# A change to a kernel

A Trainium2 kernel in raw Bass. Each change is traced through the code before it is run; then its result is given, and at the end why.

## The inputs

From the reference program:

~~~python
D_MODEL = 1024
BATCH = 1
SEQ = 256
DEPTH = 4
CHUNK = 64
Q_BLOCK = 128
N_MIXERS = 3
N_FOX = (DEPTH + 2) // 3
N_GLA = (DEPTH + 1) // 3
N_HGRN = DEPTH // 3
EPS = 1e-6
FOX_HEADS = 16
FOX_HEAD_DIM = D_MODEL // FOX_HEADS
FOX_IN = 4 * D_MODEL + FOX_HEADS
GLA_HEADS = 4
GLA_DK = D_MODEL // 2 // GLA_HEADS
GLA_DV = D_MODEL // GLA_HEADS
GLA_RANK = 16
GLA_TAU = 16.0
GLA_IN = 2 * GLA_HEADS * GLA_DK + 2 * D_MODEL + GLA_RANK
HGRN_EXPAND = 128
HGRN_HEADS = D_MODEL // HGRN_EXPAND
HGRN_DV = D_MODEL // HGRN_HEADS
HGRN_IN = 4 * D_MODEL
PEER_HEADS = 8
PEER_NKEYS = 128
PEER_EXPERTS = PEER_NKEYS * PEER_NKEYS
PEER_DQ = 256
PEER_TOPK = 16
PEER_TOKEN_BLOCK = 128
kernel_name = "hybrid_fox_gla_hgrn2_peer_trunk"
_drawn_inputs = setup_inputs
def setup_inputs(seed: int = 0) -> dict:
    key = jax.random.key(seed)
    ks = jax.random.split(key, 24)
    nrm = jax.random.normal
    D = D_MODEL
    f32 = jnp.float32
    return {
        "x": nrm(ks[0], (BATCH, SEQ, D), f32),
        "norm_mix": 1.0 + 0.05 * nrm(ks[1], (DEPTH, D), f32),
        "norm_ffn": 1.0 + 0.05 * nrm(ks[2], (DEPTH, D), f32),
        "fox_w_in": nrm(ks[3], (N_FOX, D, FOX_IN), f32) * D ** -0.5,
        "fox_b_f": 2.0 + 0.5 * nrm(ks[4], (N_FOX, FOX_HEADS), f32),
        "fox_q_gain": 1.0 + 0.05 * nrm(ks[5], (N_FOX, FOX_HEAD_DIM), f32),
        "fox_k_gain": 1.0 + 0.05 * nrm(ks[6], (N_FOX, FOX_HEAD_DIM), f32),
        "fox_w_out": nrm(ks[7], (N_FOX, D, D), f32) * D ** -0.5,
        "gla_w_in": nrm(ks[8], (N_GLA, D, GLA_IN), f32) * D ** -0.5,
        "gla_w_up": nrm(ks[9], (N_GLA, GLA_RANK, GLA_HEADS * GLA_DK), f32) * GLA_RANK ** -0.5,
        "gla_b_alpha": 0.1 * nrm(ks[10], (N_GLA, GLA_HEADS * GLA_DK), f32),
        "gla_out_gain": 1.0 + 0.05 * nrm(ks[11], (N_GLA, GLA_HEADS, GLA_DV), f32),
        "gla_w_out": nrm(ks[12], (N_GLA, D, D), f32) * D ** -0.5,
        "hgrn_w_in": nrm(ks[13], (N_HGRN, D, HGRN_IN), f32) * D ** -0.5,
        "hgrn_lb_logits": 0.5 * nrm(ks[14], (DEPTH, D), f32),
        "hgrn_out_gain": 1.0 + 0.05 * nrm(ks[15], (N_HGRN, HGRN_HEADS, HGRN_DV), f32),
        "hgrn_w_out": nrm(ks[16], (N_HGRN, D, D), f32) * D ** -0.5,
        "peer_w_q": nrm(ks[17], (DEPTH, D, PEER_HEADS * PEER_DQ), f32) * D ** -0.5,
        "peer_sub_keys": nrm(ks[18], (DEPTH, PEER_HEADS, 2, PEER_NKEYS, PEER_DQ // 2), f32) * (PEER_DQ // 2) ** -0.5,
        "peer_u": nrm(ks[19], (DEPTH, PEER_EXPERTS, D), f32) * D ** -0.5,
        "peer_v": nrm(ks[20], (DEPTH, PEER_EXPERTS, D), f32) * (PEER_HEADS * PEER_TOPK) ** -0.5,
    }
def setup_inputs(seed=0):
    import zlib
    import numpy as np
    out = dict(_drawn_inputs(seed))
    spreads = {}
    factors = {'fox_k_gain': 2.739}
    for name, (base, spread) in spreads.items():
        noise = np.random.default_rng([zlib.crc32(name.encode()), seed]).standard_normal(out[name].shape)
        drawn = base * np.exp(spread * noise) if base else spread * noise
        out[name] = __import__('jax').numpy.asarray(drawn.astype(out[name].dtype))
    for name, factor in factors.items():
        out[name] = (out[name] * factor).astype(out[name].dtype)
    return out
~~~

## The kernel

This version passes the check below. Parts that the changes do not touch are left out, as marked.

~~~python
from contextlib import ExitStack
import numpy as np
import concourse.bass as bass
from concourse import mybir
ALU = mybir.AluOpType
ACT = mybir.ActivationFunctionType
F32 = mybir.dt.float32
F32R = mybir.dt.float32r
U32 = mybir.dt.uint32
BF16 = mybir.dt.bfloat16
F16 = mybir.dt.float16
AX = mybir.AxisListType
P = 128
D = 1024
SEQ = 256
TT = SEQ // P
DC = D // P
# ... lines 18 to 23 left out
PH, NK, TOPK = 8, 128, 16
GATE_SCALE = 2.0 ** 14
NCH = NK
HALF = NCH // 2
# ... lines 28 to 31 left out
RAW, HI, LO = 4, 4, 2
# ... lines 33 to 37 left out
V_BANKS = (0, 2, 1, 3)
# ... lines 39 to 45 left out
QUERY_BANKS = (4, 5, 7)
SUMMED = 2 * PH - 2
KIND = ["fox", "gla", "hgrn", "fox"]
GROUPS = {"fox": 4, "gla": 3, "hgrn": 4}
# ... lines 50 to 56 left out
class Plan:
    def __init__(self):
        self.layers = []
        n = ev = tq = gu = fox = pw = 0
        for l, kind in enumerate(KIND):
# ... lines 62 to 71 left out
            n += NCH
            L["v"] = n
            n += NCH
# ... lines 75 to 79 left out
            else:
                L["masks"] = [(L["out"] + 1 + tt) % HI for tt in range(TT)]
                L["banks"] = CORE_BANKS[kind]
# ... lines 83 to 87 left out
GATE_AT = (GROUPS["fox"] - 1) * DC
PIECES = 2 * DC
PRM = {}
# ... lines 91 to 119 left out
def build(nc, stream, x, prm_d, wup_d, sk_d, out):
    N = PLAN.slabs
    with ExitStack() as ctx:
# ... lines 123 to 127 left out
        xx = sb("xx", [P, DC, 2, SEQ], F32R)
        xhi, xlo = xx[:, :, 0, :], xx[:, :, 1, :]
        big = sb("big", [P, NCH * SEQ])
        raw = sb("raw", [P, RAW, D])
        hi = sb("hi", [P, HI, D], F32R)
        lo = sb("lo", [P, LO, D], F32R)
# ... lines 134 to 151 left out
        ps = ctx.enter_context(nc.psum_tensor("ps", [P, 8, 512], F32))
        s_raw = [sem(f"s_raw{i}") for i in range(RAW)]
        s_hi, s_lo, s_used = sem("s_hi"), sem("s_lo"), sem("s_used")
# ... lines 155 to 178 left out
        s_xfree = sem("s_xfree")
        s_uc, s_uh = sem("s_uc"), sem("s_uh")
        s_whi, s_wlo = sem("s_whi"), sem("s_wlo")
# ... lines 182 to 252 left out
        def log_gate(L, h, tt=None):
            return xx[:, h] if tt is None else xx[:, h, :, tt * P:(tt + 1) * P]
        def early_heads(L):
            return HEADS[L["kind"]] * len(EARLY) // DC
        def chunk(j):
            return H[:, j, :] if isinstance(j, int) else H[:, bass.ds(j, 1), :].rearrange("p c t -> p (c t)")
        @block.sync
        def _(sp):
# ... lines 261 to 264 left out
            def load(n, s):
                sp.wait_ge(s_lo, n - RAW + 1)
                sp.dma_start(raw[:, s, :], stream[bass.ds(n, 1)].rearrange("o p c -> p (o c)")
                             if not isinstance(n, int) else stream[n]).then_inc(s_raw[s], 16)
# ... lines 269 to 279 left out
            def load_half_columns(n0):
                for j in range(DC):
                    n, nh, c = n0 + j, j // 4, 2 * (j % 4)
                    sp.wait_ge(s_lo, n - RAW + 1)
                    sp.dma_start(raw[:, n % RAW, :].rearrange("p (c w) -> p c w", c=2),
                                 stream[n0 + c:n0 + c + 2, :, nh * 512:(nh + 1) * 512].rearrange("c p w -> p c w")
                                 ).then_inc(s_raw[n % RAW], 16)
            def load_values_last(n0):
                for j in range(2 * DC):
                    n = n0 + j
                    sp.wait_ge(s_lo, n - RAW + 1)
                    sp.dma_start(raw[:, n % RAW, :], stream[n0 + (j + DC) % (2 * DC)]).then_inc(s_raw[n % RAW], 16)
            at = RAW
            for L in PLAN.layers:
                if L["kind"] == "fox":
                    n0 = L["in"] + GATE_AT
                    load_run(at, n0)
                    load_half_columns(n0)
                    at = n0 + DC
                else:
                    n0 = L["in"] + (GROUPS[L["kind"]] - 2) * DC
                    load_run(at, n0)
                    load_values_last(n0)
                    at = n0 + 2 * DC
            load_run(at, N)
            for i in range(4):
                tt, w = i % 2, slice(i // 2 * 512, (i // 2 + 1) * 512)
# ... lines 307 to 310 left out
        def _(pool):
# ... lines 312 to 318 left out
            nc.gpsimd.affine_select(out=ident[:], in_=ident[:], compare_op=ALU.not_equal, fill=1.0,
                                    base=0, pattern=[[-1, P]], channel_multiplier=1).then_inc(s_const, 1)
# ... lines 321 to 325 left out
            link(nc.gpsimd.affine_select(out=BIG0[:, 0:P], in_=BIG0[:, 0:P], compare_op=ALU.is_ge, fill=0.0,
                                         base=0, pattern=[[1, P]], channel_multiplier=-1))
            link(nc.gpsimd.tensor_copy(nur[:], BIG0[:, 0:P]))
            link(nc.gpsimd.iota(BIG0[:, P:P + 2 * TOPK], pattern=[[1, TOPK], [0, 2]], base=0, channel_multiplier=0,
                                allow_small_or_imprecise_dtypes=True))
            link(nc.gpsimd.tensor_copy(iap[:].rearrange("p a b -> p (a b)"), BIG0[:, P:P + 2 * TOPK]))
            link(nc.gpsimd.iota(BIG0[:, 0:P], pattern=[[1, P]], base=0, channel_multiplier=0,
# ... lines 333 to 335 left out
            link(nc.gpsimd.affine_select(out=maskb[:], in_=maskb[:], compare_op=ALU.is_ge, fill=NEG,
                                         base=0, pattern=[[-1, P]], channel_multiplier=1))
            nc.gpsimd.memset(sm[:, 59:60], 0.0).then_inc(s_const, 1)
            def keep(ap, pattern, base, cm):
                link(nc.gpsimd.affine_select(out=ap, in_=ap, compare_op=ALU.is_ge, fill=0.0,
                                             base=base, pattern=pattern, channel_multiplier=cm))
            norms = [0]
            def norm_power(out_, in_):
                norms[0] += 1
                pool.wait_ge(s_ss, norms[0])
                nc.gpsimd.tensor_tensor(out_, in_, minus_half.broadcast_to([P, in_.shape[1]]), ALU.pow).then_inc(s_sq, 1)
            def split_first(n0):
                for n in (n0, n0 + 1):
                    if n:
                        pool.wait_ge(s_lo, n)
                    pool.wait_ge(s_hi, n + 1)
                    if n >= LO:
                        pool.wait_ge(s_used, n - LO + 1)
                    nc.gpsimd.tensor_tensor(lo[:, n % LO, :], raw[:, n % RAW, :], hi[:, n % HI, :],
                                            ALU.subtract).then_inc(s_lo, 1)
# ... lines 356 to 365 left out
            def linear_constants():
# ... lines 367 to 387 left out
                link(nc.gpsimd.affine_select(out=MK[:, 7, :], in_=MK[:, 7, :], compare_op=ALU.not_equal,
                                             fill=1.0, base=0, pattern=[[-1, P]], channel_multiplier=1))
            for L in PLAN.layers:
# ... lines 391 to 393 left out
                if l:
                    pool.wait_ge(s_wlo, NCH * l)
# ... lines 396 to 410 left out
                else:
                    for tt in range(TT):
                        pool.wait_ge(s_used, L["out"] - 2 + tt)
                        nc.gpsimd.tensor_copy(hi[:, L["masks"][tt], :].rearrange("p (l t) -> p l t", t=P),
# ... lines 415 to 421 left out
        def _(act):
# ... lines 423 to 427 left out
            def round_slab(n, base):
                k = base % RAW
                act.wait_ge(s_raw[k], landed(n, base))
                if not (isinstance(n, int) and n < HI):
                    act.wait_ge(s_used, n - HI + 1)
                nc.scalar.copy(hi[:, base % HI, :], raw[:, k, :]).then_inc(s_hi, 1)
            def landed(n, base):
                return 16 * (n // RAW + 1) if isinstance(n, int) else (n + (RAW - base % RAW)) * (16 // RAW)
            def transposed(tau, gain, chunks=range(DC)):
                for c in chunks:
                    act.wait_ge(s_tp, DC * tau + (c | 1) + 1)
                    nc.scalar.activation(xhi[:, c, :], ps[:, c // 2, (c % 2) * SEQ:(c % 2 + 1) * SEQ], ACT.Copy,
                                         scale=1.0 if gain is None else prm[:, gain + c:gain + c + 1]
# ... lines 441 to 447 left out
            def evacuate(L, g):
# ... lines 449 to 456 left out
                for tt in (1, 0) if L["kind"] == "fox" and g == 2 else (0, 1):
                    for nh in range(2):
                        nc.scalar.activation(PR[:, tt, g * D + nh * 512:g * D + (nh + 1) * 512],
                                             ps[:, BANKS[g % 2] + 2 * tt + nh, :], fn,
                                             scale=MIX_SCALE[:, tt:tt + 1]).then_inc(s_ev, 1)
            def project_in(L):
                G = GROUPS[L["kind"]]
# ... lines 464 to 484 left out
            def evacuate_values(L, tt):
                g = GROUPS[L["kind"]] - 1
                act.wait_ge(s_used, L["in"] + DC * (g + 1))
                for nh in range(2):
                    nc.scalar.activation(PR[:, tt, g * D + nh * 512:g * D + (nh + 1) * 512],
                                         ps[:, BANKS[g % 2] + 2 * tt + nh, :], ACT.Copy,
# ... lines 491 to 575 left out
            def linear(L):
                kind, H_ = L["kind"], HEADS[L["kind"]]
                dv = D // H_
                banks = L["banks"]
                U = 2 * H_
                for u in range(U + 2):
                    if u == U + 1:
                        transposed(3 * L["l"] + 1, PRM[kind + "_gain"], EARLY)
                    if u < U:
# ... lines 585 to 588 left out
                        nc.scalar.activation(EB[:, u % 2].rearrange("p l t -> p (l t)"),
                                             ps[:, banks["decays"]:banks["decays"] + 2, :].rearrange("p b c -> p (b c)"),
# ... lines 591 to 597 left out
                    if u >= 2 and u % 2 == 0:
                        h = u // 2 - 1
                        act.wait_ge(s_gs, L["gu"] + u)
                        nc.scalar.copy(CS[:, h % 2, :], ps[:, banks["cross"], (h % 2) * P:(h % 2 + 1) * P]).then_inc(s_gc, 1)
                    if u >= 2:
# ... lines 603 to 605 left out
                        o = ps[:, banks["values"], (w % 2) * 256:(w % 2) * 256 + dv]
# ... lines 607 to 610 left out
            for L in PLAN.layers:
# ... lines 612 to 647 left out
                n0 = L["u"]
                for q in range(4):
                    act.wait_ge(s_xt, DC * l + 2 * q + 2)
                    nc.scalar.copy(xhi[:, 2 * q:2 * q + 2, :], XT[:, 2 * q:2 * q + 2, :]).then_inc(s_nhi, 1)
# ... lines 652 to 655 left out
                def u_steps(j0, j1):
                    with act.Fori(j0 // 4, j1 // 4) as i:
                        for s in range(4):
                            round_slab(i * 4 + (n0 + s + 2), n0 + s + 2)
# ... lines 660 to 665 left out
                for j in range(EXP_AT - 4, EXP_AT):
                    round_slab(n0 + j + 2, n0 + j + 2)
                    if j == EXP_AT - 1:
                        round_slab(n0 + j + 3, n0 + j + 3)
                    if j % 2:
                        u_pair(j // 4, j % 4)
                round_slab(n0 + EXP_AT + 3, n0 + EXP_AT + 3)
# ... lines 673 to 676 left out
                for j in range(EXP_AT, HALF):
                    if j >= EXP_AT + 2:
                        round_slab(n0 + j + 2, n0 + j + 2)
# ... lines 680 to 682 left out
                def sum_of(b):
                    return H[:, NCH - 4 + 2 * b:NCH - 2 + 2 * b, :]
# ... lines 685 to 687 left out
                def gelu_sums(i, b):
                    act.wait_ge(s_uh, i * 2 + (HALF // 2 * (l - 1) + b + 1))
                    nc.scalar.activation(H[:, bass.ds(i * 4 + 2 * b, 2), :].rearrange("p c t -> p (c t)"),
                                         sum_of(b).rearrange("p c t -> p (c t)"), ACT.Gelu).then_inc(s_cev, 1)
                def sum_step(i, s, first=False):
                    round_slab(i * 4 + (n0 + s + 2), n0 + s + 2)
# ... lines 694 to 702 left out
                with act.Fori(HALF // 4 + 1, NCH // 4 - 1) as i:
                    for s in range(4):
                        sum_step(i, s)
                for s in range(3):
                    sum_step(NCH // 4 - 1, s)
                round_slab(L["v"] + 1, L["v"] + 1)
                n0 = L["v"]
                def round_w(j, s, wait=True):
                    if wait:
                        act.wait_ge(s_used, j + (n0 - 3))
                    nc.scalar.copy(xhi[:, s, :], chunk(j)).then_inc(s_whi, 1)
                for half in range(2):
                    j0 = half * HALF
                    act.wait_ge(s_hm, GL * l + 2 + (half + 1) * GB)
                    for s in range(2):
                        if half == 0:
                            act.wait_ge(s_xfree, 2 * l + s + 1)
                        round_w(j0 + s, s, wait=half == 1)
                    if half == 0:
                        gelu_sums(NCH // 4 - 1, 0)
                        corrections(NCH // 4 - 1, 1)
                    def v_step(i, s, k):
                        n = k + (n0 + j0 + 2)
                        if not isinstance(i, int) or n < N:
                            round_slab(n, n0 + s + 2)
                        if not isinstance(i, int) or i == 0 or s < 2:
                            round_w(k + (j0 + 2), (s + 2) % 4, wait=not (isinstance(i, int) and half == 0 and k < 2))
                        if half == 0 and isinstance(i, int) and i == 0 and s == 0:
                            gelu_sums(NCH // 4 - 1, 1)
                    steps(act, HALF, v_step, first=True)
        @block.vector
        def _(dve):
# ... lines 735 to 743 left out
            def split_slab(n, base):
                dve.wait_ge(s_hi, n + 1)
                if not (isinstance(n, int) and n < LO):
                    dve.wait_ge(s_used, n - LO + 1)
                nc.vector.tensor_tensor(lo[:, base % LO, :], raw[:, base % RAW, :], hi[:, base % HI, :],
                                        ALU.subtract).then_inc(s_lo, 1)
            def transposed(tau, gain, chunks=range(DC)):
                for c in chunks:
                    dve.wait_ge(s_xhi, DC * tau + (c | 1) + 1)
                    nc.vector.scalar_tensor_tensor(
                        out=xlo[:, c, :], in0=ps[:, c // 2, (c % 2) * SEQ:(c % 2 + 1) * SEQ],
                        scalar=1.0 if gain is None else prm[:, gain + c:gain + c + 1], in1=xhi[:, c, :],
                        op0=ALU.mult, op1=ALU.subtract).then_inc(s_xlo, 1)
            def mean_squares(out_, in_, n):
                nc.vector.tensor_scalar(out_, in_, 1.0 / n, EPS, ALU.mult, ALU.add).then_inc(s_ss, 1)
                ab["sq"] += 1
                return ab["sq"]
            def residual(r, n, banks):
                for i in range(4):
                    nh, tt = divmod(i, 2)
# ... lines 764 to 767 left out
                    w = resid[:, tt, nh * 512:(nh + 1) * 512]
                    nc.vector.tensor_tensor(w, ps[:, banks[2 * tt + nh], :], w, ALU.add).then_inc(s_res, 1)
# ... lines 770 to 779 left out
            def scale_rows(stage, bank):
                dve.wait_ge(s_rr, ab["rr"])
                link(nc.vector.tensor_copy(RB[stage], ps[:, bank, 0:SEQ]))
# ... lines 783 to 791 left out
            def scaled_low(l, q):
                dve.wait_ge(s_nhi, 4 * l + q + 1)
                w = slice(2 * q, 2 * q + 2)
                nc.vector.tensor_tensor(xlo[:, w, :], XT[:, w, :], xhi[:, w, :], ALU.subtract).then_inc(s_nlo, 1)
# ... lines 796 to 854 left out
            def fox_core(L):
# ... lines 856 to 864 left out
                sig = lambda half: PR[:, :, 3 * D + half * 512:3 * D + (half + 1) * 512]
                def gate_out_of_psum(half):
                    dve.wait_ge(s_used, gate_slab + 4 * (half + 1))
                    for tt in range(TT):
                        nc.vector.tensor_scalar(sig(half)[:, tt, :], ps[:, 6 + tt, :], MIX_SCALE[:, tt:tt + 1],
                                                -87.0 if half == 0 else None, ALU.mult,
                                                *((ALU.max,) if half == 0 else ())).then_inc(s_fg, 1)
# ... lines 872 to 996 left out
            def linear_core(L):
                kind, H_ = L["kind"], HEADS[L["kind"]]
                dv = D // H_
                banks = L["banks"]
# ... lines 1001 to 1015 left out
                for u in range(U + 1):
# ... lines 1017 to 1042 left out
                    if u >= 1:
# ... lines 1044 to 1046 left out
                        half = ps[:, banks["scores"][w % 2]:banks["scores"][w % 2] + 2, :].rearrange("p b (l t) -> p b l t", t=P)
# ... lines 1048 to 1053 left out
                        nc.vector.copy_predicated(slots, picked[:, 0:4, :], half[:, 0]).then_inc(s_gm, 1)
                        dve.wait_ge(s_gs, g + 1)
                        dve.wait_ge(s_gm, g + 1)
                        ins = nc.vector.copy_predicated(slots, picked[:, 4:8, :], half[:, 1])
# ... lines 1058 to 1061 left out
                gain, tau = PRM[kind + "_gain"], 3 * L["l"] + 1
                transposed(tau, gain, EARLY[:2])
                dve.wait_ge(s_go, L["gu"] + U)
                late = mean_squares(sm[:, 24 + UA:24 + U], sm[:, 8 + UA:8 + U], dv)
                transposed(tau, gain, EARLY[2:])
# ... lines 1067 to 1070 left out
                transposed(tau, gain, LATE)
# ... lines 1072 to 1168 left out
            def split_w(k, n, s):
                dve.wait_ge(s_whi, n)
                nc.vector.tensor_tensor(xlo[:, s, :], chunk(k), xhi[:, s, :], ALU.subtract).then_inc(s_wlo, 1)
            def pairs(v, n):
# ... lines 1173 to 1175 left out
            def key_one_hots(i, half, at):
                dve.wait_ge(s_g, i + (at + 2))
                nc.vector.tensor_tensor(ohg[:, 1].rearrange("p t (a b) -> p t a b", b=2),
                                        pairs(iota16[:, half * HALF:(half + 1) * HALF], HALF),
                                        of_tokens(e2p, i, HALF), ALU.is_equal).then_inc(s_eq, 1)
            def row_one_hots(i):
                nc.vector.tensor_tensor(oh1[:].rearrange("p t (a b) -> p t a b", b=2), pairs(iota16[:], P),
# ... lines 1183 to 1189 left out
            def weigh(i, half, at):
                dve.wait_ge(s_g, i + (at + 3))
                v = H[:, half * HALF:(half + 1) * HALF, bass.ds(i * TB, TB)]
# ... lines 1193 to 1201 left out
            for L in PLAN.layers:
# ... lines 1203 to 1213 left out
                dve.wait_ge(s_lo, L["small"] + 2)
# ... lines 1215 to 1251 left out
                dve.wait_ge(s_lo, L["wq"] + 2)
# ... lines 1253 to 1264 left out
                        scaled_chunk(l, 2 * k - 13)
                fed, owed = [L["u"]], [0]
                def feed():
                    split_slab(fed[0], fed[0])
                    fed[0] += 1
                def spend(ns):
                    owed[0] += ns
                    while owed[0] >= ROUTE_SHARE and fed[0] <= L["u"] + HALF:
                        owed[0] -= ROUTE_SHARE
                        feed()
                feed()
                for q in range(4):
                    scaled_low(l, q)
                feed()
                for tt in range(TT):
                    route(L, tt, spend)
                while fed[0] < L["u"] + EXP_AT + 2:
                    feed()
                for tt in range(TT):
                    gate(L, tt)
                while fed[0] < L["u"] + PICKS_AT + 2:
                    feed()
                g0 = GL * l
                dve.wait_ge(s_g, g0 + 2)
                gT = ps[:, 7, 0:SEQ].unsqueeze(2).broadcast_to([P, SEQ, 2])
                link(nc.vector.tensor_scalar(gatep[:, 0], gT, GATE_SCALE, None, ALU.mult))
                mark(nc.vector.tensor_copy(e2p[:], ps[:, 6, SEQ:2 * SEQ].unsqueeze(2).broadcast_to([P, SEQ, 2])))
                nc.vector.tensor_copy(e1p[:], ps[:, 6, 0:SEQ].unsqueeze(2).broadcast_to([P, SEQ, 2])).then_inc(s_hm, 1)
                nc.vector.scalar_tensor_tensor(out=gatep[:, 1], in0=gT, scalar=GATE_SCALE, in1=gatep[:, 0],
                                               op0=ALU.mult, op1=ALU.subtract).then_inc(s_hm, 1)
                dve.wait_ge(s_hm, g0 + 2)
                key_one_hots(0, 0, g0)
                feed()
                row_one_hots(0)
                gated(0, 2 * GB * l)
                while fed[0] <= L["u"] + HALF:
                    feed()
                for half in range(2):
                    n0 = (L["u"] + HALF, L["v"])[half]
                    at, eq = g0 + half * GB, 2 * GB * l + half * GB
                    if half == 1:
                        split_w(0, NCH * l + 1, 0)
                    def sums(n, b):
                        dve.wait_ge(s_uc, n)
                        w = H[:, NCH - 4 + b:NCH - 2 + b, :]
                        nc.vector.tensor_tensor(w, ps[:, U_BANKS[b]:U_BANKS[b] + 2, 0:SEQ], w, ALU.add).then_inc(s_uh, 1)
                    def g_step(i, s, k):
                        first, last = isinstance(k, int) and k < 4, isinstance(k, int) and k >= HALF - 4
                        following = (0, 1, at + GB, eq + GB) if last else (i + 1, half, at, eq)
                        more = not (half == 1 and last)
                        split_slab(k + (n0 + 1), n0 + s + 1)
                        if half == 0 and (s == 2 or s == 0 and not first):
                            sums(i * 2 + (HALF // 2 * l + s // 2), 2 - s)
                        if half == 1 and first and s == 0:
                            sums(HALF // 2 * (l + 1), 2)
                        if half == 1 and not (isinstance(k, int) and k == HALF - 1):
                            split_w(k + 1, k + (NCH * l + 2), (s + 1) % 4)
                        if s == 1:
                            if first:
                                dve.wait_ge(s_cev, (1 + HALF) * l + 1 + HALF // 2 * (half + 1))
                            weigh(i, half, at)
                        if more and s == 1:
                            key_one_hots(*following[:3])
                        if more and s == 2:
                            row_one_hots(following[0])
                        if more and s == 3:
                            gated(following[0], following[3])
                    steps(dve, HALF, g_step, first=True)
                n0 = L["v"] + HALF
                dve.wait_ge(s_wlo, NCH * l + HALF)
                split_w(HALF, NCH * l + HALF + 1, 0)
                def v_step(i, s, k):
                    if not (isinstance(k, int) and k == HALF - 1):
                        split_slab(k + (n0 + 1), n0 + s + 1)
                        split_w(k + (HALF + 1), k + (NCH * l + HALF + 2), (s + 1) % 4)
                steps(dve, HALF, v_step)
                residual(2 * l + 2, L["end"], V_BANKS)
        @block.tensor
        def _(pe):
            def product(out_, lh, ll, rh, rl, start, stop):
# ... lines 1345 to 1386 stand in the diff
                ins.then_inc(s_used, 1)
            def last_step(n, c, banks, r=None):
                pe.wait_ge(s_lo, n + 1)
                for i in range(4):
                    nh, tt = divmod(i, 2)
                    t, w = slice(tt * P, (tt + 1) * P), slice(nh * 512, (nh + 1) * 512)
                    ins = product(ps[:, banks[2 * tt + nh], :], xhi[:, c, t], xlo[:, c, t],
                                  hi[:, n % HI, w], lo[:, n % LO, w], False, True)
                    ins.then_inc(s_fin if i < 3 else s_used, 1)
                for q in range(4) if r is not None else ():
                    for tt in range(TT):
                        resid_transposed(r, tt, (2 * q, 2 * q + 1), 2 if q < 2 else 3 if (q, tt) == (2, 0) else 4)
            def resid_transposed(r, tt, chunks, added):
                pe.wait_ge(s_res, 4 * r + added)
                for c in chunks:
                    ins = tile_transposed(c, tt, resid[:, tt, :])
                    if tt == 1:
                        ins.then_inc(s_tp, 1)
            def scale_spread(stage, bank):
                for tt in range(TT):
                    ins = nc.tensor.matmul(ps[:, bank, tt * P:(tt + 1) * P], ones[:].broadcast_to([P, P]),
                                           DG[stage][:, tt, :], start=True, stop=True)
                ins.then_inc(s_rr, 1)
            def tile_transposed(c, tt, rows):
                o = (c % 2) * SEQ + tt * P
                return nc.tensor.transpose(ps[:, c // 2, o:o + P], rows[:, c * P:(c + 1) * P], ident[:])
            def transposed(chunks, src):
                for c in chunks:
                    for tt in range(TT):
                        ins = tile_transposed(c, tt, src(tt))
                    ins.then_inc(s_tp, 1)
            def project_in(L):
                kind, tau = L["kind"], 3 * L["l"]
                for n in range(L["small"], L["in"]):
                    pe.wait_ge(s_xlo, DC * tau + 2)
                    col_step(n, n, ps[:, 0, 0:SEQ], tau)
                for g in range(GROUPS[kind] - (kind == "fox")):
                    if kind == "fox" and g == 2:
                        pe.wait_ge(s_ct, L["fox"] + 1)
                    if g == 1:
                        pe.wait_ge(s_xlo, DC * (tau + 1))
                        if kind == "hgrn":
                            pe.wait_ge(s_lbc, 2)
                        else:
                            pe.wait_ge(s_da, HANDED[L["l"]][0] + 1)
                    if g >= 2:
                        pe.wait_ge(s_ev, L["ev"] + 4 * (g - 1))
                    if g == 2 and kind != "fox":
                        pe.wait_ge(s_tqd, L["tq"] + HEADS[kind] // 2)
                        if kind == "gla":
                            pe.wait_ge(s_tqa, L["tq"] + HEADS[kind] // 2)
                    for c in range(DC):
                        n = L["in"] + g * DC + c
                        row_step(n, n, c, BANKS[g % 2], c == 0, c == DC - 1, tau if g == 0 else None)
                        if kind != "hgrn" and n == L["in"] + 2:
                            pe.wait_ge(s_dg, 2 * L["l"] + 1 - (L["l"] > 2))
                            scale_spread("mix", 1)
                        if kind == "fox":
                            fox_early(L, n - L["in"])
                        else:
                            linear_early(L, n - L["in"])
                        if kind == "hgrn" and n == L["in"]:
                            pe.wait_ge(s_lb, 1)
                            pe.wait_ge(s_xlo, DC * tau + 4)
                            for q in range(DC):
                                ins = nc.tensor.matmul(ps[:, q // 4, (q % 4) * P:(q % 4 + 1) * P],
                                                       lbs[:, q:q + 1].broadcast_to([P, P]), ident[:],
                                                       start=True, stop=True)
                            ins.then_inc(s_lbr, 1)
                        if kind == "gla" and n == L["in"] + 4:
                            pe.wait_ge(s_wup, 16)
                            pe.wait_ge(s_low, 2)
                            pe.wait_ge(s_xlo, DC * (tau + 1))
                            for tt in range(TT):
                                ins = nc.tensor.matmul(ps[:, 2 + tt, :], LOWT[0:GLA_RANK + 1, tt * P:(tt + 1) * P],
                                                       WUP[0:GLA_RANK + 1, :], start=True, stop=True)
                            ins.then_inc(s_z, 1)
            def chunks_transposed(L, banks, at=0):
                for b in banks:
                    for c in (2 * b, 2 * b + 1):
# ... lines 1467 to 1489 left out
            def fox(L):
# ... lines 1491 to 1497 left out
                def gate_piece(p):
                    j, q = divmod(p, 2)
                    n, half, c = gate_slab + j, j // 4, 2 * (j % 4) + q
                    if q == 0:
                        pe.wait_ge(s_lo, n + 1)
                    w = slice(q * 512, (q + 1) * 512)
                    for tt in range(TT):
                        t = slice(tt * P, (tt + 1) * P)
# ... lines 1506 to 1509 left out
                        ins = product(ps[:, 6 + tt, :], xhi[:, c, t], xlo[:, c, t],
                                      hi[:, n % HI, w], lo[:, n % LO, w], c == 0, c == DC - 1)
# ... lines 1512 to 1563 left out
            def fox_out(L):
                f, tau = L["fox"], 3 * L["l"] + 1
                gates = 4 * f + 3, 4 * f + 4
                heads = FOX_HEADS * (f + 1)
                free = (s_fg, gates[0]), (s_fg, gates[1]), (s_o, heads - 1), (s_o, heads)
                for c in range(DC - 1):
# ... lines 1570 to 1572 left out
                    row_step(L["out"] + c, L["out"] + c, c, None, c == 0, False, tau, FOX_BANKS, free if c == 0 else ())
                pe.wait_ge(s_xlo, DC * (tau + 1))
                last_step(L["out"] + DC - 1, DC - 1, FOX_BANKS, 2 * L["l"] + 1)
            def linear_out(L):
                units = L["gu"] + 2 * HEADS[L["kind"]]
                free = {"gla": ((s_gr, units), (s_gr, units), (s_gc, units // 2), (s_go, units)),
                        "hgrn": ((s_gx, units), (s_gx, units), (s_gr, units), (s_gr, units))}[L["kind"]]
                for c in range(DC - 1):
# ... lines 1581 to 1583 left out
                    row_step(L["out"] + c, L["out"] + c, c, BANKS[0], c == 0, False, 3 * L["l"] + 1, None,
                             free if c == 0 else ())
# ... lines 1586 to 1600 left out
            def decays(L, u):
# ... lines 1602 to 1608 left out
                for part in range(2):
                    for b in range(2):
                        ins = nc.tensor.matmul(ps[:, L["banks"]["decays"] + b, :], log_gate(L, h, tt)[:, part, :],
                                               hi[:, L["masks"][tt], b * 512:(b + 1) * 512],
                                               start=part == 0, stop=part == 1)
                ins.then_inc(s_gd, 1)
            def linear(L):
                kind, H_ = L["kind"], HEADS[L["kind"]]
                dv = D // H_
                G, banks = GROUPS[kind], L["banks"]
                vg = (G - 1) * D
                U = 2 * H_
                def scores(u):
# ... lines 1622 to 1628 left out
                    b = banks["scores"][u % 2]
                    if tt == 1:
                        nc.tensor.matmul(ps[:, banks["cross"], (h % 2) * P:(h % 2 + 1) * P], KS[:, h % 2, :],
# ... lines 1632 to 1637 left out
                    t = slice(tt * P, (tt + 1) * P)
                    nc.tensor.matmul(ps[:, b + 1, 3 * P:4 * P], TR[:, H_ + h, t], TR[:, h, t],
                                     start=True, stop=True).then_inc(s_gs, 1)
                def values(u):
# ... lines 1642 to 1647 left out
                    o = ps[:, banks["values"], (u % 2) * 256:(u % 2) * 256 + dv]
# ... lines 1649 to 1668 left out
            def key_scores(L, tt, queries=None):
                for b in range(4):
                    for q in range(4):
                        c = 4 * b + q
                        if queries is not None and c % 2 == 0:
                            if c < SUMMED:
                                pe.wait_ge(s_qs, SUMMED * queries + c + 2)
                            else:
                                pe.wait_ge(s_cev, (1 + HALF) * queries + 1)
                        ins = nc.tensor.matmul(ps[:, b, q * NK:(q + 1) * NK], QT[:, c, tt * P:(tt + 1) * P],
                                               SK[:, c * NK:(c + 1) * NK], start=True, stop=True)
                    ins.then_inc(s_sc, 1)
            def g_product(i, oh, at):
                pe.wait_ge(s_ohg, i + (oh + 1))
                pe.wait_ge(s_hm, i + (at + 2))
                for t in range(TB):
                    o = ps[:, 6 + t // 8, t % 8 * HALF:(t % 8 + 1) * HALF]
                    for q in range(2):
                        ins = nc.tensor.matmul(o, oh1[:, t, :], ohg[:, q, t, :], start=q == 0, stop=q == 1)
                ins.then_inc(s_g, 1)
            pe.wait_ge(s_const, 1)
            resid_transposed(0, 0, range(DC), 2)
            resid_transposed(0, 1, range(DC), 4)
            for L in PLAN.layers:
                l, kind = L["l"], L["kind"]
                project_in(L)
                if kind == "fox":
                    fox(L)
                    fox_out(L)
                else:
                    linear(L)
                    linear_out(L)
                c0 = (1 + HALF) * l + 1
                for c in range(2 * PH):
                    if 3 <= c <= SUMMED:
                        pe.wait_ge(s_qs, SUMMED * l + c - 2)
                    n, bank = L["wq"] + c, QUERY_BANKS[min(c, SUMMED) % 3]
                    if c < SUMMED:
                        sum_col_step(n, n, bank, tau=3 * l + 2 if c == 0 else None)
                    else:
                        col_step(n, n, ps[:, bank, (c % 2) * SEQ:(c % 2 + 1) * SEQ])
                    if c == 4:
                        pe.wait_ge(s_dg, 2 * l + 2 - (l > 1))
                        scale_spread("ffn", 6)
                pe.wait_ge(s_sk, 16 * (l + 1))
                key_scores(L, 0, l)
                n0 = L["u"]
                def u_steps(j0, j1):
                    with pe.Fori(j0 // 4, j1 // 4) as i:
                        for s in range(4):
                            if s % 2 == 0:
                                pe.wait_ge(s_cev, i * 2 + (c0 + s // 2 - 1))
                            col_step(i * 4 + (n0 + s), n0 + s, ps[:, 4 + s // 2, (s % 2) * SEQ:(s % 2 + 1) * SEQ])
                def sum_step(i, s, first=False, last=False):
                    if s == 2 and first:
                        pe.wait_ge(s_cev, c0 + HALF // 2)
                    if s % 2 == 0 and not first:
                        pe.wait_ge(s_uh, i * 2 + (HALF // 2 * (l - 1) + s // 2 - 1))
                    sum_col_step(i * 4 + (n0 + s), n0 + s, U_BANKS[s], (0, 1) if last and s == 3 else ())
                    if s == 0:
                        g_product(i, 2 * GB * l - GB, GL * l - GB)
                for j in range(4):
                    if j == 2:
                        pe.wait_ge(s_cev, c0)
                    col_step(n0 + j, n0 + j, ps[:, 4 + j // 2, (j % 2) * SEQ:(j % 2 + 1) * SEQ],
                             pairs=4 * l if j == 0 else None)
                u_steps(4, SCORES_AT)
                pe.wait_ge(s_rt, 3 * (TT * l + 1))
                key_scores(L, 1)
                u_steps(SCORES_AT, PICKS_AT)
                pe.wait_ge(s_route, TT * (l + 1))
                for w in range(3):
                    for tt in range(TT):
                        o = (w % 2) * SEQ + tt * P
                        ins = nc.tensor.transpose(ps[:, 6 + w // 2, o:o + P], ROUT[tt][:, w, :], ident[:])
                    if w:
                        ins.then_inc(s_g, 1)
                u_steps(PICKS_AT, HALF)
                for s in range(4):
                    sum_step(HALF // 4, s, first=True)
                with pe.Fori(HALF // 4 + 1, NCH // 4 - 1) as i:
                    for s in range(4):
                        sum_step(i, s)
                for s in range(4):
                    sum_step(NCH // 4 - 1, s, last=True)
# ... lines 1754 to 1764 stand in the diff
def slabs_of_rows(w):
    n = w.shape[1] // D
    return w.reshape(DC, P, n, D).transpose(2, 0, 1, 3).reshape(n * DC, P, D)
def slabs_of_columns(w):
    n = w.shape[1] // P
    return w.reshape(DC, P, n, P).transpose(2, 1, 0, 3).reshape(n, P, D)
def narrow_slab(w):
    return slabs_of_columns(np.concatenate([w, np.zeros((D, P - w.shape[1]), w.dtype)], axis=1))
def kernel(x, norm_mix, norm_ffn, fox_w_in, fox_b_f, fox_q_gain, fox_k_gain, fox_w_out,
           gla_w_in, gla_w_up, gla_b_alpha, gla_out_gain, gla_w_out,
           hgrn_w_in, hgrn_lb_logits, hgrn_out_gain, hgrn_w_out,
           peer_w_q, peer_sub_keys, peer_u, peer_v):
    import concourse.bacc as bacc
    from concourse.bass_utils import run_bass_kernel_spmd
    stream = np.empty((PLAN.slabs, P, D), np.float32)
    def put(n, slabs):
        stream[n:n + len(slabs)] = slabs
    w_in = {"fox": fox_w_in, "gla": gla_w_in, "hgrn": hgrn_w_in}
    w_out = {"fox": fox_w_out, "gla": gla_w_out, "hgrn": hgrn_w_out}
    for L in PLAN.layers:
        l, kind = L["l"], L["kind"]
        which = L["fox"] if kind == "fox" else 0
        wi, wo = np.asarray(w_in[kind][which]), np.asarray(w_out[kind][which])
        wide = GROUPS[kind] * D
        if SMALL[kind]:
            put(L["small"], narrow_slab(wi[:, wide:]))
        put(L["in"], slabs_of_rows(wi[:, :wide]))
        put(L["out"], slabs_of_rows(wo))
        put(L["wq"], slabs_of_columns(np.asarray(peer_w_q[l])))
        u = np.asarray(peer_u[l]).reshape(P, NCH, DC, P)
        put(L["u"], u.transpose(1, 3, 2, 0).reshape(NCH, P, D))
        put(L["v"], np.asarray(peer_v[l]).reshape(P, NCH, D).transpose(1, 0, 2))
    def columns(a):
        return np.asarray(a).reshape(-1, DC, P).transpose(2, 0, 1).reshape(P, -1)
    prm = np.zeros((P, NPRM), np.float32)
    for name, a in (("mix", norm_mix), ("ffn", norm_ffn), ("gla_gain", gla_out_gain), ("hgrn_gain", hgrn_out_gain),
                    ("lb", hgrn_lb_logits)):
        c = columns(a)
        prm[:, PRM[name]:PRM[name] + c.shape[1]] = c
    for name, a in (("qg", fox_q_gain), ("kg", fox_k_gain)):
        a = np.asarray(a)
        prm[:, PRM[name]:PRM[name] + 2] = np.concatenate([a, a], axis=1).T
    prm[0:FOX_HEADS, PRM["bf"]:PRM["bf"] + 2] = np.asarray(fox_b_f).T
    wup = np.concatenate([np.asarray(gla_w_up[0]), np.asarray(gla_b_alpha)], axis=0)
    sk = np.asarray(peer_sub_keys).transpose(0, 4, 1, 2, 3).reshape(DEPTH, P, 2 * PH * NK)
    nc = bacc.Bacc("TRN2", target_bir_lowering=False, num_devices=1)
    arrays = {"stream": stream, "x": np.asarray(x).reshape(SEQ, D), "prm": prm, "wup": wup, "sk": sk}
    aps = {k: nc.dram_tensor(f"in_{k}", a.shape, F32, kind="ExternalInput").ap() for k, a in arrays.items()}
    out = nc.dram_tensor("out_0", (SEQ, D), F32, kind="ExternalOutput").ap()
    build(nc, aps["stream"], aps["x"], aps["prm"], aps["wup"], aps["sk"], out)
    r = run_bass_kernel_spmd(nc, [{f"in_{k}": np.ascontiguousarray(a) for k, a in arrays.items()}], core_ids=[0])
    return r.results[0]["out_0"].reshape(1, SEQ, D)
~~~

## The check

Each version is built for the chip and then run in the instruction-level simulator with its race detector on. The run must end, and the outputs must be finite and agree with the reference within bounds. A version can fail by a data race, a semaphore race, a deadlock, NaN or inf, wrong values, a read of memory that it has not written, or a refusal by the build. The simulator fills memory that was never written with NaN and refuses most reads of bytes that still belong to an earlier tile.

## Change 1, to the kernel above

~~~diff
--- before.py
+++ after.py
@@ -1345,42 +1345,52 @@
                 nc.tensor.matmul(out_, lh, rh, start=start, stop=False)
                 nc.tensor.matmul(out_, lh, rl, start=False, stop=False)
                 return nc.tensor.matmul(out_, ll, rh, start=False, stop=stop)
-            def row_step(n, base, c, bank, start, stop, tau=None, banks=None, free=()):
+            def row_step(n, base, c, bank, start, stop, tau=None, banks=None, free=(), weighed=None):
+                quarters = [(ps[:, bank + 2 * tt + nh if banks is None else banks[2 * tt + nh], :],
+                             slice(tt * P, (tt + 1) * P), slice(nh * 512, (nh + 1) * 512))
+                            for tt in range(TT) for nh in range(2)]
                 if tau is not None:
                     pe.wait_ge(s_xlo, DC * tau + c + 1)
+                if weighed is not None:
+                    pe.wait_ge(s_whi, weighed)
+                pe.wait_ge(s_hi, n + 1)
+                for i, (o, t, w) in enumerate(quarters):
+                    if free:
+                        pe.wait_ge(*free[i])
+                    nc.tensor.matmul(o, xhi[:, c, t], hi[:, base % HI, w], start=start, stop=False)
+                if weighed is not None:
+                    pe.wait_ge(s_wlo, weighed)
+                for o, t, w in quarters:
+                    nc.tensor.matmul(o, xlo[:, c, t], hi[:, base % HI, w], start=False, stop=False)
                 pe.wait_ge(s_lo, n + 1)
-                for tt in range(TT):
-                    t = slice(tt * P, (tt + 1) * P)
-                    for nh in range(2):
-                        w = slice(nh * 512, (nh + 1) * 512)
-                        o = bank + 2 * tt + nh if banks is None else banks[2 * tt + nh]
-                        if free:
-                            pe.wait_ge(*free[2 * tt + nh])
-                        ins = product(ps[:, o, :], xhi[:, c, t], xlo[:, c, t],
-                                      hi[:, base % HI, w], lo[:, base % LO, w], start, stop)
+                for o, t, w in quarters:
+                    ins = nc.tensor.matmul(o, xhi[:, c, t], lo[:, base % LO, w], start=False, stop=stop)
                 ins.then_inc(s_used, 1)
-            def col_step(n, base, out_, tau=None, freed=(), pairs=None):
-                pe.wait_ge(s_lo, n + 1)
+            def col_step(n, base, out_, tau=None, pairs=None):
+                pe.wait_ge(s_hi, n + 1)
                 for c in range(DC):
                     if tau is not None:
                         pe.wait_ge(s_xlo, DC * tau + c + 1)
                     if pairs is not None and c % 2 == 0:
                         pe.wait_ge(s_nlo, pairs + c // 2 + 1)
                     w = slice(c * P, (c + 1) * P)
-                    ins = product(out_, hi[:, base % HI, w], lo[:, base % LO, w], xhi[:, c, :], xlo[:, c, :],
-                                  c == 0, c == DC - 1)
-                    if c in freed:
-                        ins.then_inc(s_xfree, 1)
+                    nc.tensor.matmul(out_, hi[:, base % HI, w], xhi[:, c, :], start=c == 0, stop=False)
+                    nc.tensor.matmul(out_, hi[:, base % HI, w], xlo[:, c, :], start=False, stop=False)
+                pe.wait_ge(s_lo, n + 1)
+                for c in range(DC):
+                    w = slice(c * P, (c + 1) * P)
+                    ins = nc.tensor.matmul(out_, lo[:, base % LO, w], xhi[:, c, :], start=False, stop=c == DC - 1)
                 ins.then_inc(s_used, 1)
             def sum_col_step(n, base, bank, freed=(), tau=None):
-                pe.wait_ge(s_lo, n + 1)
+                pe.wait_ge(s_hi, n + 1)
                 for c in range(DC):
                     if tau is not None:
                         pe.wait_ge(s_xlo, DC * tau + c + 1)
-                    w = slice(c * P, (c + 1) * P)
-                    nc.tensor.matmul(ps[:, bank, :], hi[:, base % HI, w], xx[:, c, :, :].rearrange("p a t -> p (a t)"),
-                                     start=c == 0, stop=False)
-                    ins = nc.tensor.matmul(ps[:, bank, 0:SEQ], lo[:, base % LO, w], xhi[:, c, :],
+                    nc.tensor.matmul(ps[:, bank, :], hi[:, base % HI, c * P:(c + 1) * P],
+                                     xx[:, c, :, :].rearrange("p a t -> p (a t)"), start=c == 0, stop=False)
+                pe.wait_ge(s_lo, n + 1)
+                for c in range(DC):
+                    ins = nc.tensor.matmul(ps[:, bank, 0:SEQ], lo[:, base % LO, c * P:(c + 1) * P], xhi[:, c, :],
                                            start=False, stop=c == DC - 1)
                     if c in freed:
                         ins.then_inc(s_xfree, 1)
@@ -1754,11 +1764,13 @@
                 for half in range(2):
                     n0 = L["v"] + half * HALF
                     def v_step(i, s, k):
-                        pe.wait_ge(s_wlo, k + (NCH * l + half * HALF + 1))
+                        weighed = k + (NCH * l + half * HALF + 1)
                         if half == 1 and isinstance(k, int) and k == HALF - 1:
+                            pe.wait_ge(s_wlo, weighed)
                             last_step(k + n0, s, V_BANKS, 2 * l + 2 if l < DEPTH - 1 else None)
                             return
-                        row_step(k + n0, n0 + s, s, None, isinstance(k, int) and half == 0 and k == 0, False, None, V_BANKS)
+                        row_step(k + n0, n0 + s, s, None, isinstance(k, int) and half == 0 and k == 0, False, None, V_BANKS,
+                                 weighed=weighed)
                         if half == 0 and s == 0:
                             g_product(i, 2 * GB * l + GB, GL * l + GB)
                     steps(pe, HALF, v_step, first=half == 0)
~~~

### Trace

1. The diff in order.
 - `row_step`: builds `quarters` (four PSUM outputs). It waits `s_hi` before the xhi·hi products, `s_wlo` (if `weighed`) before the xlo·hi products, and `s_lo` only before the xhi·lo products.
 - `col_step`: drops `freed`, waits `s_hi` first, runs hi products over 8 chunks, then `s_lo`, then lo products.
 - `sum_col_step`: same split; `s_xfree` increments move to the lo loop.
 - `v_step` on PE: the leading `s_wlo` wait becomes `weighed`; the last step keeps it.

2. `quarters` order. The index is 2·tt+nh, so i=0..3 is (0,0),(0,1),(1,0),(1,1). `free[i]` equals the old `free[2 * tt + nh]`, and banks likewise. For `V_BANKS = (0, 2, 1, 3)` the four outputs are banks 0, 2, 1, 3, all different. `start` sits on the first matmul in each bank and `stop` on the last, so no first_mm clears another open group. This is in order.

3. Is hi valid after `s_hi >= n+1`? `round_slab` writes `hi[:, base % HI, :]` with `.then_inc(s_hi, 1)`, slab after slab on ScalarE. Slab n+4 reuses the slot only after `s_used >= n+1`, which the last lo matmul raises after `s_lo >= n+1`. So neither the PE nor the splitter's read of hi is overtaken. It closes.

4. `col_step` in the u phase: j=0 has `pairs=4*l`, so c=0 waits `s_nlo >= 4l+1`, c=6 waits 4l+4, and the odd chunks follow their pair. The lo loop reads xhi chunks already covered. Bank sharing: slab s=1 starts in columns 256..511 only after slab s=0 has finished all its products, so clearing the bank's bits harms nothing. The printed callers pass no `freed`; calls in omitted lines cannot be judged.

5. `sum_col_step` with `freed=(0, 1)`: hi products of all chunks come before the lo loop. The increment for chunk c therefore follows every read of `xx[:, c]`; the tensor-engine page of the Trainium skill says matmuls start and complete in program order. `round_w` into xhi 0 and 1 waits `2 * l + s + 1`: safe.

6. What did the early `s_lo` wait also order? For queries, banks 4, 5, 7 are released by `s_qs` waits and `s_xlo`. For `key_scores`, `s_qs` through 14l+14 and `s_cev` c0 free banks 4, 5 and 7 before the u phase. In `project_in`, `s_xlo`, `s_ev`, `s_da` and `s_lbc` stand explicitly. Nothing printed there rests on `s_lo`.

7. Now `v_step`, k=0, half 0. Old: `pe.wait_ge(s_wlo, NCH*l + 1)` came before any matmul. New: `s_whi >= 128l+1`, `s_hi >= v+1`, then four start matmuls into banks 0, 2, 1, 3. Question: who last read banks 0..3, and does the new pair of waits cover that reader?

8. Which banks are `U_BANKS`? The line is left out, but the printed waits bound it. The u phase uses banks 4 and 5 by `ps[:, 4 + s // 2, ...]`, and `g_product` uses 6 and 7. At the first `sum_step`, s=0 and s=1 wait for no evacuation; only `if s == 2 and first` waits `s_cev >= c0+32`. The last `s_cev` wait on PE before s=0 was i=15, s=2: `s_cev >= 30 + c0`, so the pair just put in bank 5 may be undrained. `U_BANKS[0]` and `[1]` can then not be 5 and are likely not 4, and 6 and 7 hold the routing transposes. They likely lie in 0..3, whose scores `s_route` has released. By the wait, `U_BANKS[2]` and `[3]` fit 4 and 5.

9. The DVE read of that first pair is `sums(n, 0)`: `nc.vector.tensor_tensor(w, ps[:, U_BANKS[b]:U_BANKS[b] + 2, 0:SEQ], w, ALU.add).then_inc(s_uh, 1)`. In `g_step`, half 0, s==2 gives n = 2i+32l+1. First trip i=0: n=32l+1. Middle i=8: n=32l+17. Last i=15, k=62: n=32l+31, b=0. That last read holds slabs u+124 and u+125. DVE order near the end is: k=61 `weigh(15)`; k=62 `split_slab(u+127)`, then `sums(32l+31, 0)`; k=63 `split_slab(v)`; then half 1 `split_w(0)`, raising `s_wlo` to 128l+1. VectorE is FIFO, so the old `s_wlo` wait implied that the sum was done.

10. Does `s_whi >= 128l+1` imply it? On ScalarE, `round_w(0, 0)` follows `act.wait_ge(s_hm, GL*l+2+GB)` and `s_xfree >= 2l+1`. `g_product`'s wait i+(at+2) shows one `s_hm` step per group after the initial two, so that value is met by `weigh(15)` at k=61, before the sum at k=62. `s_xfree` comes from PE in slab u+127, whose lo loop needs `s_lo >= u+128`, raised by the split at k=62, again just before the sum. `gelu_sums(NCH // 4 - 1, 0)`, which waits on `s_uh`, is issued after both `round_w` calls. `round_slab(v)` and `round_slab(v+1)` come earlier still and wait on nothing that the sum raises.

11. PE's own waits: `sum_step(31, 2)` waits `s_uh >= 62 + 32(l-1) + 0` = 32l+30, one short of the last b=0 sum. `g_product(31)` waits `s_hm` 2+15 on the layer base. Neither reaches 32l+31. The new waits on `s_wlo` and `s_lo` in `row_step` come only after the four start matmuls.

12. So the k=0 xhi·hi matmuls can overwrite `U_BANKS[0]` and `[1]` while DVE still has `sums(32l+31, 0)` to run. The window is narrow in time: after the split of u+127, DVE runs the sum, while PE runs the lo chunks and ScalarE rounds one chunk. No semaphore orders them. The PSUM page of the Trainium skill says a TensorE write with a VectorE read in one bank and quadrant at once is a collision, so the fault is both an overwrite and a bank conflict.

13. Later trips: k=1 follows k=0's `s_wlo` wait on the same queue, hence the sum. The final `sums(32(l+1), 2)` reads banks 4 and 5 by step 8, away from `V_BANKS`. Half 1 accumulates into the same banks with no DVE reader until `residual`. xhi reuse: `round_w(k+2)` waits `s_used` v+k-1, freeing slot (k+2)%4. Those close.

14. Weighing: no cycle, no illegal operand and no unwritten read was found. The unordered pair in step 12 recurs in every layer, since l only shifts the bases. A race detector that works on ordering reports it on any schedule. The remaining doubt is the unprinted `U_BANKS` line. Forecast: a data race between the DVE sum and the first value matmuls.

Verdict before the run: it fails with a data race (chance of passing: 9 in 100).

### Result

The version failed with a data race.

~~~text
PsumBankConflict: PSUM bank conflict (core 0): PE WRITE(ps) and the earlier DVE READ(ps) both use PSUM bank 2, partitions 0-31, and nothing orders them: the earlier instruction is DVE instruction #777 and engine PE is only synchronized with DVE instructions through #776.
Prior Instruction I-5428 : DVE TensorTensor wait:S[s_uc]>=31 out=[dt.float32@big_set+31744:[[32768, 128], [1, 512]]] in=[dt.float32@ps_set+1024:[[4096, 128], [512, 2], [1, 256]], dt.float32@big_set+31744:[[32768, 128], [1, 512]]] op=AluOpType.add  update:S[s_uh]++1
Current Instruction I-12313 :  PE Matmult out=[dt.float32@ps_set+1024:[[4096, 128], [1, 512]]] in=[dt.float32r@hi_set+1536:[[4096, 128], [1, 512]], dt.float32r@xx_set:[[4096, 128], [1, 128]]] start_tensor_calc=True stop_tensor_calc=False tile_size=(128, 128) tile_position=(0, 0) 
~~~

## Trying a fix

Step 12 found this fault. The DVE read at `ps_set+1024` covers banks 2 and 3, with `s_uc>=31` and H chunk 124: `sums(31, 0)` of layer 0. The PE write is the `start` matmul for tt=0, nh=1. The repair tried here supplies `s_uh >= 32l+31` on PE.

~~~diff
--- before.py
+++ after.py
@@ -1762,4 +1762,5 @@
                 for s in range(4):
                     sum_step(NCH // 4 - 1, s, last=True)
+                pe.wait_ge(s_uh, HALF // 2 * (l + 1) - 1)
                 for half in range(2):
                     n0 = L["v"] + half * HALF
~~~

Each layer has 32 sums, so `HALF // 2 * (l + 1) - 1` names the last b=0 sum. That sum waits on `s_uc`, which likely covers the ScalarE read of the pair too. It needs no PE work behind the new wait, so no cycle forms, and the 32nd increment follows the 31st on VectorE. The main risk is another bank in the gla or hgrn layers whose reader only the early `s_lo` wait had covered, because the run stopped in layer 0. Chance of passing: 80 in 100.

The patched version passed the check.

The pass confirms that `s_uh >= 32l+31` on PE closes the reported pair and brings no deadlock, and the run raises no conflict in the gla and hgrn layers; the patched version was not run on a chip. It cures the fault and keeps the change's split waits. It gives up only a head start for k=0's first quarter, into bank 0, which this sum does not read. That `s_uc` covers the ScalarE read rests on left-out lines.

## Why change 1 failed

The rule: a PE write and a DVE read of one bank and quadrant need an order. It comes from the message and the PSUM page.

Formerly `pe.wait_ge(s_wlo, ...)` stood before every value matmul. `split_w(0, NCH * l + 1, 0)` follows the last sum of half 0 on DVE, so that wait covered the read.

A chip would be exposed: by the PSUM page an actual overlap raises `PSUM_COLLISION` and corrupts reads, and an early `start` matmul overwrites the unsummed values. Not run on a chip.

The trace in hindsight. The forecast was right. Steps 9 to 12 decided it, and they hold. Step 8 inferred `U_BANKS` from printed waits because its line is left out; the message settles that its first pair is banks 2 and 3. Step 13 is false for k = 0 and k = 1 of half 0: "`round_w(k+2)` waits `s_used` v+k-1", while the code passes `wait=not (isinstance(i, int) and half == 0 and k < 2)`, so no such wait is made there. For k = 1 the printed `round_slab` of slab v+3 stands before `round_w` on ScalarE and waits `s_used` v, which covers the last reads of slab u+127. For k = 0 the `round_slab` of slab v+2 waits only `s_used` v-1, so what covers it may lie in the left-out `corrections`. The patched version leaves those lines alone and passed. The recurrence in later layers, step 14, was not seen in a run, since the failing version stopped in layer 0.

To carry over. When a matmul's wait is split so that some products start earlier, check what else the delayed semaphore ordered through its producer's queue, above all the last read of the PSUM banks that the first `start` matmul overwrites.
